# A change to a kernel

A Trainium2 kernel in raw Bass. Each change is traced through the code before it is run; then its result is given, and at the end why.

## The inputs

From the reference program:

~~~python
D_MODEL = 1024
BATCH = 1
SEQ = 256
DEPTH = 2
MEM_LEN = 256
N_EVEN = (DEPTH + 1) // 2
N_ODD = DEPTH // 2
MIX_WIDTH = D_MODEL
A_WIDTH = MIX_WIDTH // 2
A_CONV = 3
B_WIDTH = MIX_WIDTH - A_WIDTH
POOL_WINDOWS = (2, 4, 8, 16)
B_GROUP = B_WIDTH // len(POOL_WINDOWS)
IN_COLS = 3 * A_WIDTH + B_WIDTH
C_CONV = 31
XATTN_HEADS = 4
XATTN_HEAD_DIM = D_MODEL // XATTN_HEADS
D_FF = ((8 * D_MODEL // 3 + 255) // 256) * 256
N_EXPERTS = 8
TOP_K = 2
D_FF_EXPERT = 7 * D_MODEL // 2
EPS = 1e-6
HEAD_DIM = 64
ROPE_DIM = HEAD_DIM // 4
ROPE_THETA = 500000.0
NORM_EPS = 1e-6
NEG_INF = -1e30
FORCE_SCORE = 1e6
MOBA_HEADS = D_MODEL // (2 * HEAD_DIM)
MOBA_BLOCK = 256
MOBA_TOPK = 3
MOBA_QCHUNK = 32
DIFF_HEADS = D_MODEL // (4 * HEAD_DIM)
DIFF_VDIM = 2 * HEAD_DIM
DIFF_QCHUNK = 128
MOBA_W = MOBA_HEADS * HEAD_DIM
DIFF_QK_W = DIFF_HEADS * 2 * HEAD_DIM
DIFF_V_W = DIFF_HEADS * DIFF_VDIM
EVEN_IN = 3 * MOBA_W + 2 * DIFF_QK_W + DIFF_V_W
EVEN_MIX = MOBA_W + DIFF_V_W
def setup_inputs(seed=0):
    out = dict(first_inputs(seed))
    for name, value in second_inputs(seed + 1).items():
        if name != "x":
            out[name + "_2"] = value
    return out
def setup_inputs(seed=0):
    import zlib
    import numpy as np
    out = dict(_drawn_inputs(seed))
    spreads = {}
    factors = {'ev_pool_scale': 3.487,
     'od_ln_g': 2.895,
     'od_ln_b': 3.144,
     'xa_norm': 8.0,
     'xa_norm_mem': 3.671,
     'norm1_g_2': 8.0,
     'norm2_g_2': 4.464,
     'final_g_2': 8.281,
     'ev_lambda_2': 8.0,
     'ev_subln_g_2': 8.0,
     'od_cmp_pos_2': 5.312,
     'od_cmp_b1_2': 52.304,
     'od_cmp_b2_2': 64.0,
     'moe_bg_2': 8.0,
     'moe_be_2': 8.0}
    for name, (base, spread) in spreads.items():
        noise = np.random.default_rng([zlib.crc32(name.encode()), seed]).standard_normal(out[name].shape)
        drawn = base * np.exp(spread * noise) if base else spread * noise
        out[name] = jnp.asarray(drawn.astype(out[name].dtype))
    for name, factor in factors.items():
        out[name] = (out[name] * factor).astype(out[name].dtype)
    return out
~~~

## The kernel

This version passes the check below. Parts that the changes do not touch are left out, as marked.

~~~python
from contextlib import ExitStack
import concourse.bass as bass
import numpy as np
from concourse import mybir
F32 = mybir.dt.float32
I32 = mybir.dt.int32
BF16 = mybir.dt.bfloat16
ALU = mybir.AluOpType
ACT = mybir.ActivationFunctionType
AX = mybir.AxisListType
P = 128
T = 256
TC = T // P
D = 1024
KD = D // P
# ... lines 16 to 23 left out
E2, E2_FF = 16, 256
EG, EPG = 4, 4
HD = 64
MOBA_H, DIFF_H, NSA_H, NSA_KV = 8, 4, 16, 4
# ... lines 28 to 38 left out
def _lay(**parts):
    at = 0
    for name, n in parts.items():
        CONST[name] = (at, n)
        at += n
# ... lines 44 to 50 stand in the diff
HP, QP = P // 2, P // 4
CAPS = [3 * QP if i < PAIRED else HP for i in range(E1)]
# ... lines 53 to 58 left out
GROUP_CAP = 3 * QP
DEAL = 4
GROUP_CAPS = [GROUP_CAP, GROUP_CAP, HP, HP]
GROUP_MOST = [T, T // 2, T // 3, T // 4]
GROUP_MORE = [(g, at, min(P, n - at + 1 & ~1)) for g, (n, cap) in enumerate(zip(GROUP_MOST, GROUP_CAPS)) for at in range(cap, n, P)]
def shape_constants():
    c = np.zeros((P, NCONST), np.float32)
    def put(name, a):
        at, n = CONST[name]
        c[:, at:at + n] = np.asarray(a, np.float32).reshape(P, n)
    p = np.arange(P)
    pos = (np.arange(TC)[None, :] * P + p[:, None])
# ... lines 71 to 76 stand in the diff
    for m in range(P):
        if m % HD < half:
# ... lines 79 to 81 left out
    put("rot", rot)
    for b in range(2):
        put(f"dup{b}", (p[:, None] == p[None, :] % HD + HD * b))
    inv = (np.float32(THETA) ** (-np.arange(0, ROPE, 2, dtype=np.float32) / np.float32(ROPE))).astype(np.float32)
    ang = (np.arange(T, dtype=np.float32)[:, None] * inv[None, :]).astype(np.float32)
# ... lines 87 to 140 left out
        self.b, self.n, self.freed, self.before = b, n, freed, before
# ... lines 142 to 149 left out
def stacked_blocks_kernel(nc, A, consts_dram, counts_dram, slots_dram, out):
    with ExitStack() as ctx:
        def sb(name, shape, dt=F32):
            return ctx.enter_context(nc.sbuf_tensor(name, shape, dt))[:]
# ... lines 154 to 157 left out
        xn = sb("xn", [P, KD, T])
        memT = sb("memT", [P, KD, T])
# ... lines 160 to 167 left out
        ones = sb("ones", [P, P])
        mean_of = sb("mean_of", [P, P])
        roots = sb("roots", [P, 3, 2 * DIFF_H])
# ... lines 171 to 175 left out
        router2 = sb("router2", [P, 2, KD, EG + E2])
        gate_w = sb("gate_w", [P, KD, 3 * NSA_H])
        cmp_w2 = sb("cmp_w2", [P, 2, CMP_F // P, HD])
        rowbias = sb("rowbias", [1, 2, EG + E2])
        b2v = sb("b2v", [1, HD])
        lamrow = sb("lamrow", [1, 4, HD])
        lam = sb("lam", [P, 8])
# ... lines 183 to 188 stand in the diff
        gates = sb("gates", [P, TC, 3 * NSA_H])
        mx = sb("mx", [P, 4, TC])
# ... lines 191 to 219 left out
        PBUF = 4
# ... lines 221 to 240 left out
        slot_no, earlier, token_no = (slot_const[:, 0:T], slot_const[:, T:T + P], slot_const[:, T + P:SLOT_BASE])
# ... lines 242 to 263 left out
        x_group = [xn[:, :, i * GROUP_CAP:(i + 1) * GROUP_CAP] for i in range(2)]
        x_group.append(memT.rearrange("p k t -> p (k t)")[:, D + T:].rearrange("p (k n) -> p k n", k=KD))
        x_group.append(zf[:, at_z + 5 * EG:at_z + 5 * EG + KD * GROUP_CAP].rearrange("p (k n) -> p k n", k=KD))
# ... lines 267 to 272 left out
        g_ith = kT[:, 7, 24:24 + EG * EG].rearrange("p (i g) -> p i g", i=EG)
        g_prod = kT[:, 7, 176:176 + TC * EG * EG].rearrange("p (c i g) -> p c i g", c=TC, i=EG)
# ... lines 275 to 280 stand in the diff
        def ada_acc(a):
            home = sq.rearrange("p k t -> p (k t)") if a.in_sq else att
            return home[:, a.i % 2 * WBLK:(a.i % 2 + 1) * WBLK]
        mixed = xn
        PSB = [ctx.enter_context(nc.psum_tensor(f"bank{b}", [P, 512], F32))[:] for b in range(8)]
        def con(name):
            at, n = CONST[name]
            return const[:, at:at + n]
# ... lines 289 to 297 left out
        bank_full = [sem(f"bank_full{b}") for b in range(8)]
        bank_free = [sem(f"bank_free{b}") for b in range(8)]
# ... lines 300 to 317 left out
        root_ready = sem("root_ready")
# ... lines 319 to 350 left out
        xtok_ready = sem("xtok_ready")
        gather_ready = sem("gather_ready")
        gathered = sem("gathered")
# ... lines 354 to 377 left out
        logits_copied = sem("logits_copied")
# ... lines 379 to 394 left out
        def fill(b, freed=None):
# ... lines 396 to 403 left out
        def fill_turn(freed=None):
            turn_at[0] = (turn_at[0] + 1) % 4
            return fill(turn_at[0], freed)
# ... lines 407 to 435 left out
        def col_load(W, at, n=WBLK, to=0):
            src = W[:, at:at + n].rearrange("(k p) n -> p k n", p=P)
            return lambda b: (kblk(b)[:, :, to:to + n], src)
        def row_load(W, at, n=WBLK, to=0):
# ... lines 440 to 467 left out
        def linear(W, c0, n, done, beside=None, starts=None):
# ... lines 469 to 480 left out
        def token_linear(W, c0, n, done, beside=None):
# ... lines 482 to 493 left out
        def root_of(st, freed, bank=None):
# ... lines 495 to 499 left out
        def norm(h_at, to_xn=True, shifted=False, freed=None, bank=None):
            st = Stage()
            st.h, st.raw = h_at, None
            st.sq = count(sq_ready, 4)
            st.xn = count(xn_ready, KD) if to_xn else None
            st.scaled = count(scaled_ready, KD) if shifted else None
            if freed is None:
                freed = (scaled_ready, st.scaled + KD) if shifted else (xn_ready, st.xn + KD)
            root_of(st, freed, bank)
            sum_of(st)
            return st
# ... lines 511 to 515 left out
        def column_norm(h_at, raw, bank=None):
            st = Stage()
            st.h, st.sq, st.xn, st.scaled = h_at, count(sq_ready, 4), None, None
            root_of(st, (var_ready, counted(var_ready) + 1), bank)
            st.sum, st.added = count(sum_ready, 1), 0
            st.raw, st.raws = raw, count(raw_ready, 4)
            return st
        def raw_units(st, units, banks):
            st.raw_units = [(b, u, [f, fill(bank, f.freed)]) for (b, u, f), bank in zip(units, banks)]
            b, u, fills = st.raw_units[-1]
# ... lines 526 to 693 left out
        def cross(l, h_at, kv, beside, beside_out=None):
# ... lines 695 to 747 left out
        route1.fill = fill_turn()
        route1.n, route1.comb = count(route_ready, 1), counted(comb_ready)
        route1.step, route1.turn = count(route_step, 2), count(logits_copied, 1)
# ... lines 751 to 774 left out
        def four_fills(sem):
            return [fill_turn((sem, count(sem, 1) + 1)) for _ in range(4)]
# ... lines 777 to 809 left out
        twin.sq, twin.xn, twin.scaled = count(sq_ready, 4), count(xn_ready, KD), count(scaled_ready, KD)
        twin.spread = count(spread_ready, 1)
        root_of(twin, (evened, counted(evened) + 2))
        twin.again = fill_turn((h_ready, twin.h + 4))
        count(h_ready, 4)
# ... lines 815 to 824 stand in the diff
            r.slots, r.sort, r.most = count(slots_landed, 16), count(sort_ready, 1), count(most_ready, 1)
            r.take = count(gather_ready, 2)
            st.groups, st.steps, st.blocks_begin = [], [], len(blocks)
            st.sg, st.before, st.paired, st.width = counted(sg_ready), [], False, GROUP_CAP
            st.gather = four_fills(gathered) + four_fills(gathered)
            r.weights_fill, r.weights = fill_turn((weights_ready, count(weights_ready, 1) + 1)), counted(weights_ready)
            r.comb = counted(comb_ready)
            r.pos_fills = [fill_turn((comb_ready, count(comb_ready, 1) + 1)) for _ in range(EG // 2)]
# ... lines 833 to 903 left out
        def rope_linear(W, c0, n, raw=None):
# ... lines 905 to 955 left out
        od2.norm = norm(moe2[0].h, shifted=True, freed=(evened, counted(evened) + 2))
# ... lines 957 to 977 left out
        for st in od2.kv:
# ... lines 979 to 998 left out
        for i, st in enumerate(od2.cmp):
# ... lines 1000 to 1019 left out
        for i, st in enumerate(od2.cmp):
# ... lines 1021 to 1066 left out
        def _(sp):
# ... lines 1068 to 1113 left out
            for st in moe2:
# ... lines 1115 to 1128 left out
                with sp.If(sp.value_load(most2[0:1, st.l:st.l + 1], min_val=0, max_val=T) > GROUP_CAP):
                    for b in blocks[at - SLOTS:at]:
                        released(b)
                    for m, (g, at_slot, w) in enumerate(GROUP_MORE):
                        of = sp.value_load(order2[0:1, st.l * EG + g:st.l * EG + g + 1], min_val=0, max_val=EG - 1)
# ... lines 1134 to 1162 left out
        def _(pe):
            def open_bank(f):
                if f.before is not None:
                    pe.wait_ge(*f.before.freed)
                return PSB[f.b]
# ... lines 1168 to 1181 left out
            def shifted_unit(st, i, ready=None, middle=None):
                b, u, fills = st.raw_units[i]
# ... lines 1184 to 1196 left out
            def raws(st):
                return lambda k: pe.wait_ge(raw_ready, st.raws + k // 2 + 1)
# ... lines 1199 to 1232 left out
            def normed(st):
                return lambda k: pe.wait_ge(xn_ready, st.xn + k + 1)
# ... lines 1235 to 1252 left out
            def pe_mean_squares(st, n=10):
                if n:
                    busy(st.idle, n)
                pe.wait_ge(sum_ready, st.sum + 1)
                ps = open_bank(st.fill)
                for c in range(TC):
                    for j in range(2):
                        mm = nc.tensor.matmul(ps[:, c:c + 1], sq[:, j, c * P:(c + 1) * P], mean_of[:, 0:1],
                                              start=j == 0, stop=j == 1)
                mm.then_inc(bank_full[st.fill.b], 1)
# ... lines 1263 to 1268 left out
            def pe_norm(st, n=10):
                pe_mean_squares(st, n)
                pe_roots(st)
                busy(st.idle, 4 if st.scaled is not None else 2)
# ... lines 1273 to 1390 left out
            def pe_memory_kv(st, of=None):
                def ready(k):
# ... lines 1393 to 1413 left out
            def gate_up(x, of=None):
                landed(x.gate)
                landed(x.up)
                for j, f in enumerate(x.units):
                    ps = open_bank(f)
                    src = xn if of is None or j >= 2 else of.raw
                    ready = None if of is None else {0: raws(of), 2: normed(of)}.get(j)
# ... lines 1421 to 1657 left out
            def scatter_slots(st, ready):
                for f in st.y:
                    pe.wait_ge(*f.freed)
                pe.wait_ge(scatter_ready, ready)
# ... lines 1662 to 1681 left out
            def ada_sums(adas):
                for a in adas:
                    pe.wait_ge(ada_ready, a.n + 1)
                    ps = open_bank(a.fill)
# ... lines 1686 to 1698 stand in the diff
                for c in range(TC):
                    mm = nc.tensor.transpose(PSB[st.fill.b][:, T + c * n:T + (c + 1) * n], logit_rows[0:n, c * P:(c + 1) * P],
                                             ident[0:n, 0:n])
                mm.then_inc(logits_turned, 1)
            def pe_spread(fills, x):
                for u, f in enumerate(fills):
# ... lines 1705 to 1710 left out
            def tokens_by_row(fills, route, n, x=xn):
                for i, f in enumerate(fills):
                    if i == 1:
                        turn_logits(route, n)
                    ps = open_bank(f)
                    for k in range(4):
                        mm = nc.tensor.transpose(ps[:, k * P:(k + 1) * P],
                                                 x[:, i % 2 * 4 + k, i // 2 * P:(i // 2 + 1) * P], ident)
                    mm.then_inc(bank_full[f.b], 1)
            def count_tokens(st, chosen, n):
# ... lines 1721 to 1723 left out
                for i, parts in enumerate(([(earlier, 0)], [(ones[:], 0), (earlier, 1)], [(ones[:], 0), (ones[:], 1)])):
                    for m, (w, c) in enumerate(parts):
                        mm = nc.tensor.matmul(ps[:, i * n:(i + 1) * n], w, chosen[:, c, :],
# ... lines 1727 to 1736 stand in the diff
                pe.wait_ge(gather_ready, r.take + 1)
                for k, f in enumerate(st.gather):
                    ps = open_bank(f)
                    for c in range(TC):
                        mm = nc.tensor.matmul(ps[:, 0:EG * GROUP_CAP].rearrange("p (g n) -> p g n", g=EG),
                                              xn_tok[:, c, k * P:(k + 1) * P], g_take[:, :, c, 0:GROUP_CAP],
# ... lines 1743 to 1783 left out
            def pe_excess(st):
                l = st.l
                done, copied, made = excess_product[l], excess_copied[l], excess_made[l]
                pe.wait_ge(most_ready, st.route.most + 1)
# ... lines 1788 to 1953 left out
            pe.wait_ge(xtok_ready, 4)
# ... lines 1955 to 1998 left out
            def twin_spread():
                pe.wait_ge(root_ready, twin.root + 1)
# ... lines 2001 to 2004 left out
            shifted_unit(twin, 0, raws(twin), twin_means)
            twin_turn()
            shifted_unit(twin, 1, None, twin_spread)
            pe_linear(r[1], xn, normed(twin))
            rotate(r[0], 0)
            pe_linear(r[2], xn, None)
# ... lines 2011 to 2016 stand in the diff
            rotate(r[2], 8)
            scores, rest = pe_maps(ev2.att)
# ... lines 2019 to 2036 left out
            pe.wait_ge(root_ready, ev2.heads.root + 1)
# ... lines 2038 to 2095 left out
                        mm = nc.tensor.matmul(ps[:, at:at + QP], part_hid[:, i, o, fc * P:(fc + 1) * P], con("fold"),
                                              start=True, stop=True)
# ... lines 2098 to 2156 left out
        def _(act):
            def full(f):
                act.wait_ge(bank_full[f.b], f.n)
                return PSB[f.b]
# ... lines 2161 to 2165 left out
            def root(st, n=TC):
                act.wait_ge(var_ready, st.var + 1)
                nc.scalar.activation(roots[:, 1, 0:n], roots[:, 0, 0:n], ACT.Sqrt).then_inc(std_ready, 1)
            def shift_rows(st, shift):
                for k in range(KD):
                    act.wait_ge(scaled_ready, st.scaled + k + 1)
                    nc.scalar.activation(xn[:, k, :], xn[:, k, :], ACT.Identity, bias=shift(k)).then_inc(xn_ready, 1)
            def copy_unit(st, dst, i, scale=None, of=None):
                b, u, f = st.units[i]
                d = dst(i)
                if of is not None and i < 2:
                    act.wait_ge(evened, of.even + i + 1)
# ... lines 2178 to 2180 left out
                if scale is None:
                    nc.scalar.copy(d, ps).then_inc(f.freed[0], 1)
                else:
                    nc.scalar.activation(d, ps, ACT.Copy, scale=scale).then_inc(f.freed[0], 1)
            def copy_shifted(st, to, scale=1.0):
                for i, (b, u, fills) in enumerate(st.raw_units):
                    act.wait_ge(evened, st.even + i + 1)
                    for c, f in enumerate(fills):
                        ins = nc.scalar.activation(to[:, 2 * i + c, :], full(f)[:, 0:T], ACT.Identity, scale=scale,
                                                   bias=shift_out[:, i, c:c + 1])
                    ins.then_inc(fills[0].freed[0], 1)
# ... lines 2192 to 2198 left out
            def act_attention(st, q_unit):
                def exps(j):
                    act.wait_ge(score_ready, st.score + j.i + 1)
                    p = p_att[:, j.i % PBUF]
                    for c in range(TC):
                        ins = nc.scalar.activation(p[:, c, 0:j.W], p[:, c, 0:j.W], ACT.Exp,
                                                   bias=mx[:, j.i % PBUF, c:c + 1], accum_out=den[:, j.i % PBUF, c:c + 1])
# ... lines 2206 to 2213 left out
                def output(j):
                    if j.last:
# ... lines 2216 to 2220 left out
                        nc.scalar.copy(dst, ps).then_inc(mix_ready, 1)
# ... lines 2222 to 2235 left out
            def act_maps(st):
                units = st.units
                def exps(u):
                    for half, f in enumerate(u.late_fill):
                        act.wait_ge(score_ready, st.score + 3 * u.i + half + 1)
                        for s in range(2):
                            at = 4 + 2 * half + s
                            ins = nc.scalar.activation(u.late[half][:, s, :], PSB[f.b][:, s * T:(s + 1) * T], ACT.Exp,
                                                       bias=u.less[:, at:at + 1], accum_out=u.mass[:, at:at + 1])
# ... lines 2245 to 2247 left out
                def turned(u):
                    for r, f in enumerate(u.turn):
                        nc.scalar.copy(u.pT[:, r * 2 * T:(r + 1) * 2 * T], full(f)).then_inc(probT_ready, 1)
                def output(u):
# ... lines 2252 to 2255 left out
                    nc.scalar.copy(dst, ps).then_inc(mix_ready, 1)
# ... lines 2257 to 2278 left out
            def act_gates(units, first=0, last=None, w=T, of=None):
                for i in range(first, len(units) if last is None else last):
                    if of is not None and i < 2:
                        act.wait_ge(evened, of.even + i + 1)
# ... lines 2283 to 2286 left out
            def act_turned(st, x, paired=None):
# ... lines 2288 to 2292 left out
                nc.scalar.copy(hid[:, x.c % 2, :, 0:w], ps[:, 0:HC * at].rearrange("p (j t) -> p j t", j=HC)[:, :, 0:w])\
                    .then_inc(bank_free[x.turn.b], 1)
# ... lines 2295 to 2302 left out
            def copy_places(st, w):
                nc.scalar.copy(scatter[0:w, :], full(st.place)[0:w, 0:T]).then_inc(scatter_ready, 1)
            def act_doubles(st):
                for d, x in enumerate(st.doubles):
# ... lines 2307 to 2314 left out
                    else:
# ... lines 2316 to 2318 left out
                        if x.up_part is not None:
                            act.wait_ge(*x.two.tile[2])
                            act.wait_ge(*x.two.tile[3])
                            nc.scalar.copy(y_upper, PSB[x.two.fill.b][HP:P, :]).then_inc(up_parted, 1)
# ... lines 2323 to 2327 left out
            def copy_triple_y(st):
                y0, y1 = st.y
                full(y0)
                nc.scalar.copy(y_slot[0:3 * QP, 0:512], PSB[y0.b][0:3 * QP, :])
                nc.scalar.copy(y_slot[HP:3 * QP, 512:D], PSB[y0.b][3 * QP:P, :]).then_inc(y_ready, 1)
                nc.scalar.copy(y_upper, full(y1)[HP:P, :]).then_inc(y_halved, 1)
            def act_gathered(st):
                for i, f in enumerate(st.gather):
                    nc.scalar.copy(xn[:, 2 * i:2 * i + 2, 0:st.width],
                                   full(f).rearrange("p (c t) -> p c t", c=2)[:, :, 0:st.width]).then_inc(gathered, 1)
            def act_spread(fills):
# ... lines 2339 to 2354 stand in the diff
            def act_route(st, *parts):
                act.wait_ge(route_step, st.step + 1)
# ... lines 2357 to 2359 left out
            def copy_group_y(x):
                if x.paired:
                    nc.scalar.copy(y_slot[:, 0:512], full(x.y[0])).then_inc(y_ready, 1)
                else:
                    copy_triple_y(x)
# ... lines 2365 to 2380 stand in the diff
                    c0, c1 = x.c
                    if prev is not None:
# ... lines 2383 to 2408 left out
            def act_excess(st):
                l = st.l
                done, copied, made = excess_product[l], excess_copied[l], excess_made[l]
                act.wait_ge(most_ready, st.route.most + 1)
# ... lines 2413 to 2421 stand in the diff
                            nc.scalar.activation(gate_lower[0][0:w, :], PSB[0][0:w, :], ACT.Silu).then_inc(copied, 1)
                            act.wait_ge(done, 9 * m + 4 + 3 * n)
                            nc.scalar.copy(hid[:, 0, :, 0:w], PSB[2].rearrange("p (j t) -> p j t", j=HC)[:, :, 0:w])\
                                .then_inc(copied, 1)
                        act.wait_ge(done, 9 * m + 8)
                        for half in range(2):
                            ins = nc.scalar.copy(y_slot[0:w, half * 512:(half + 1) * 512], PSB[4 + half][0:w, :])
# ... lines 2429 to 2468 left out
            for i in range(4):
# ... lines 2470 to 2475 left out
                for c in range(2):
                    nc.scalar.activation(sg[:, c, :], PSB[f.b][:, c * T:(c + 1) * T], ACT.Sigmoid,
                                         bias=col("od_pw1_b", KD + 2 * i + c)).then_inc(sg_ready, 1)
# ... lines 2479 to 2496 left out
            for st in moe1:
# ... lines 2498 to 2502 left out
                if st.paired:
                    nc.scalar.copy(y_slot[:, 0:512], full(st.y[0])).then_inc(y_ready, 1)
# ... lines 2505 to 2508 left out
            with act.If(act.value_load(order[0:1, E1:E1 + 1], min_val=0, max_val=T) > CAPS[0]):
                for m, (rank, at, w) in enumerate(MORE):
# ... lines 2511 to 2515 left out
                    nc.scalar.copy(scatter[0:w, :], PSB[6][0:w, 0:T]).then_inc(more_placed, 1)
# ... lines 2517 to 2521 left out
                    for half in range(2):
                        act.wait_ge(more_full, m * PER + 4 + HC * N1 + half + 1)
                        nc.scalar.copy(y_slot[0:w, half * 512:(half + 1) * 512], PSB[4 + half][0:w, :]).then_inc(more_y, 1)
# ... lines 2525 to 2527 left out
            nc.scalar.copy(rstd[0:2, :], PSB[twin.fill.b][0:2, T:2 * T]).then_inc(twin_copied, 1)
# ... lines 2529 to 2531 left out
            nc.scalar.activation(lam[0:1, 4:6], lam[0:1, 2:4], ACT.Exp).then_inc(lam_step, 1)
# ... lines 2533 to 2554 left out
            for i, st in enumerate(od2.kv):
# ... lines 2556 to 2558 left out
                for b, c, f in st.vu:
                    nc.scalar.copy(vtok[:, c, i * KW:(i + 1) * KW], full(f)[:, 0:KW]).then_inc(proj_ready, 1)
# ... lines 2561 to 2568 left out
            for i, st in enumerate(od2.cmp):
                for o, f in enumerate(st.pfills):
                    nc.scalar.copy(part_hid[:, i, o, :], full(f)[:, 0:CMP_F]).then_inc(cmp_ready, 1)
            for i, st in enumerate(od2.cmp):
                ps = full(st.hfill)
                for fc in range(CMP_F // P):
                    src, bias = ps[:, 2 * fc * QP:2 * (fc + 1) * QP], col("od_cmp_b1_2", 2 * i + fc)
# ... lines 2576 to 2584 left out
            for i, st in enumerate(od2.cmp):
                ps = full(st.ofill)
                if i == 0:
                    for hb in range(2):
                        half = slice(hb * HD, (hb + 1) * HD)
                        nc.scalar.activation(kcmp[half, :, :, hb, :].rearrange("p c o n -> p o c n"),
                                             ps[half, 0:2 * QP].rearrange("p (o c n) -> p o c n", o=2, c=2),
                                             ACT.Identity, bias=col("cmp_b2k", 0)[half]).then_inc(cmp_ready, 1)
                else:
                    for e in range(2):
                        nc.scalar.activation(vcmp[:, :, e, :], ps[:, 0:2 * HD].rearrange("p (c d) -> p c d", c=2),
                                             ACT.Identity, scale=con("rowhalf")[:, e:e + 1]).then_inc(cmp_ready, 1)
            flat_cmp = p_cmp.rearrange("p c h n -> p (c h n)")
            nc.scalar.copy(flat_cmp, full(od2.by_block)).then_inc(blockwise_ready, 1)
# ... lines 2599 to 2603 left out
            def turned_compressed():
                nc.scalar.copy(pT_cmp.rearrange("p h t -> p (h t)"), full(od2.att.second)).then_inc(csoft_ready, 1)
# ... lines 2606 to 2609 left out
            act.wait_ge(root_ready, final2.root + 1)
            for half in range(2):
                nc.scalar.activation(x_tok[:, 0, half * 512:(half + 1) * 512], full(out_fills[2 * half]), ACT.Copy,
                                     scale=roots[:, 1, 0:1]).then_inc(rows_out[0], 1)
# ... lines 2614 to 2617 left out
        def _(dve):
            steps = [0]
            def step(ins):
                steps[0] += 1
                ins.then_inc(vector_step, 1)
                return steps[0]
            def after(n):
                dve.wait_ge(vector_step, n)
            def chain(ins):
                after(step(ins))
            def full(f):
                dve.wait_ge(bank_full[f.b], f.n)
                return PSB[f.b]
# ... lines 2631 to 2634 left out
            def inv_root(st, n=TC, scale=1.0):
                nc.vector.tensor_scalar(roots[:, 0, 0:n], full(st.fill)[:, 0:n], scale, EPS, ALU.mult, ALU.add)\
                    .then_inc(var_ready, 1)
                mend_root(st, n)
            def mend_root(st, n):
# ... lines 2640 to 2644 left out
                nc.vector.scalar_tensor_tensor(y, a, 1.5, y, ALU.add, ALU.mult).then_inc(root_ready, 1)
# ... lines 2646 to 2689 left out
            def normalise_raw(st, first):
                add_squares(st)
                root = root_rows(st)
                chain(nc.vector.tensor_copy(rstd, root))
                even(first)
                dve.wait_ge(raw_ready, st.raws + 4)
                for u in range(4):
                    at = slice(2 * u, 2 * u + 2)
                    nc.vector.tensor_tensor(xn[:, at, :], st.raw[:, at, :], twice(root), ALU.mult).then_inc(xn_ready, 2)
                dve.wait_ge(xn_ready, st.xn + KD)
            def normalise(st, g, shifted=False, given=None, rooted=False, then=None):
                if rooted:
                    dve.wait_ge(spread_ready, st.spread + 1)
                    root = PSB[st.fill.b][:, T:2 * T]
                else:
                    add_squares(st)
                    root = root_rows(st)
                if given is not None:
                    dve.wait_ge(*given)
                dve.wait_ge(h_ready, st.h)
                for k in range(KD):
                    nc.vector.scalar_tensor_tensor(xn[:, k, :], h[:, k, :], g(k), root, ALU.mult, ALU.mult)\
                        .then_inc(scaled_ready if shifted else xn_ready, 1)
                if then is not None:
                    then(root)
                dve.wait_ge(xn_ready, st.xn + KD)
# ... lines 2716 to 2744 left out
            def dve_attention(st, beside):
                def scores(j):
# ... lines 2747 to 2754 left out
                    ins.then_inc(bank_free[j.s_fill.b], 1)
# ... lines 2756 to 2838 left out
            def gated(st, s):
                x, w = st.steps[s], st.width
                if s >= 2:
                    dve.wait_ge(*st.steps[s - 2].used)
                elif st.before is not None:
                    dve.wait_ge(*st.before)
                for j, f in enumerate(x.units):
# ... lines 2846 to 2848 left out
                    nc.vector.tensor_tensor(hj, sg[:, (x.at + j) % 2, 0:w], ps[:, T:T + w], ALU.mult)\
                        .then_inc(bank_free[f.b], 1)
# ... lines 2851 to 2872 left out
            def triple_first(st, x, weights=None):
# ... lines 2874 to 2876 left out
                tile_product(to[HP:3 * QP, :], c0, x.one, slice(3 * QP, P), 3, weights=weights)\
                    .then_inc(bank_free[x.one.fill.b], 1)
# ... lines 2879 to 2889 left out
            def triple_third(st, x, weights=None):
# ... lines 2891 to 2893 left out
                tile_product(to[HP:3 * QP, :], c1, x.three, slice(QP, HP), 1, weights=weights)\
                    .then_inc(bank_free[x.two.fill.b], 1)
# ... lines 2896 to 2918 left out
            def ada_columns(adas):
                for a in adas:
# ... lines 2921 to 2923 left out
                    nc.vector.tensor_reduce(to, full(a.fill).rearrange("p (j n) -> p j n", n=P), AX.X, ALU.add)\
                        .then_inc(bank_free[a.fill.b], 1)
# ... lines 2926 to 2967 left out
            def dve_route1(st, of):
# ... lines 2969 to 2971 left out
                dve.wait_ge(root_ready, of.root + 1)
                nc.vector.tensor_tensor(v, PSB[f.b][:, T:T + TC * E1].rearrange("p (c n) -> p c n", c=TC),
                                        roots[:, 1, 0:TC].unsqueeze(2).to_broadcast([P, TC, E1]), ALU.mult)\
                    .then_inc(bank_free[f.b], 1)
# ... lines 2976 to 2980 left out
                dve.wait_ge(route_step, st.step + 2)
# ... lines 2982 to 2984 left out
                nc.vector.tensor_copy(kT[:, 7, 0:(TC + 1) * E1], full(f)[:, 0:(TC + 1) * E1]).then_inc(bank_free[f.b], 1)
# ... lines 2986 to 2988 left out
                take_slots(0, CAPS[0], of=first_slot).then_inc(gather_ready, 1)
# ... lines 2990 to 3000 left out
                for src, dst in ((slot_of, slot), (comb[:, :, 0:E1], weight)):
                    for c in range(TC):
                        chain(nc.vector.tensor_tensor(prod, is_ith, src[:, c, :].unsqueeze(1).to_broadcast([P, E1, E1]),
# ... lines 3004 to 3007 left out
                chain(nc.vector.tensor_tensor(prod, is_ith, n_tokens.unsqueeze(1).to_broadcast([P, E1, E1]), ALU.mult))
                chain(nc.vector.tensor_reduce(load_of, prod, AX.X, ALU.add))
# ... lines 3010 to 3022 stand in the diff
                v = flat(5, TC * EG, EPG)
                mg, me = mred[:, 0:TC], mred[:, TC:TC + TC * EG]
                pick(gl, EG, TC, rg, con("before4"))
                nc.vector.tensor_scalar(chosen, rg, 1.0, None, ALU.is_lt).then_inc(route_ready, 1)
                chain(nc.vector.tensor_copy(flat(5, TC, E2), el))
# ... lines 3028 to 3032 left out
                nc.vector.tensor_copy(kT[:, 7, 0:(TC + 1) * EG], full(f)[:, 0:(TC + 1) * EG]).then_inc(bank_free[f.b], 1)
# ... lines 3034 to 3045 left out
                nc.vector.tensor_copy(order2[0:1, layer * EG:(layer + 1) * EG], g_order[0:1]).then_inc(order_ready, 1)
# ... lines 3047 to 3058 left out
                takes(0, GROUP_CAP).then_inc(gather_ready, 1)
# ... lines 3060 to 3062 left out
                dve.wait_ge(route_step, st.step + 2)
                chain(nc.vector.tensor_reduce(mg, eg, AX.X, ALU.add))
                chain(nc.vector.reciprocal(mg, mg))
                chain(nc.vector.tensor_tensor(rg, chosen, mg.unsqueeze(2).to_broadcast([P, TC, EG]), ALU.mult))
                chain(top2(ee, re_, EPG, TC * EG, me, ee))
                gw = flat(2, TC * EG, 1).to_broadcast([P, TC * EG, EPG])
# ... lines 3069 to 3071 left out
                chain(nc.vector.tensor_tensor(ranked, g_ith, g_tokens.unsqueeze(1).to_broadcast(square), ALU.mult))
                chain(nc.vector.tensor_reduce(g_load, ranked, AX.X, ALU.add))
                chain(nc.vector.tensor_scalar(g_load[:, EG - 1:], g_load[:, EG - 1:], float(GROUP_CAP - GROUP_CAPS[-1]), None, ALU.add))
                chain(nc.vector.tensor_reduce(g_most[0:1], g_load[0:1], AX.X, ALU.max))
# ... lines 3076 to 3083 stand in the diff
                dve.wait_ge(weights_ready, r.weights)
                def place_group(x):
# ... lines 3086 to 3088 left out
                def add_group(x):
                    dve.wait_ge(h_ready, x.h)
                    add_chunks(x.out, lambda k: mod[:, l, 5, k:k + 1], ALU.mult)
# ... lines 3092 to 3129 left out
            def dve_excess(st):
                l = st.l
                done, copied, made = excess_product[l], excess_copied[l], excess_made[l]
                dve.wait_ge(most_ready, st.route.most + 1)
# ... lines 3134 to 3161 left out
            def rotary(st, at_chunk, tmp=rot_tmp):
                for i, f in enumerate(st.rots):
                    x = z[:, at_chunk + 2 * i:at_chunk + 2 * i + 2, :]
                    nc.vector.tensor_tensor(tmp, full(f).rearrange("p (c t) -> p c t", c=2), twice(con("sin")),
                                            ALU.mult).then_inc(bank_free[f.b], 1)
# ... lines 3167 to 3220 left out
            root = PSB[norm_mem.fill.b][:, T:2 * T]
            for u in range(4):
                mp = memT[:, 2 * u:2 * u + 2, :]
                nc.vector.tensor_tensor(mp, mp, twice(root), ALU.mult).then_inc(mem_scaled, 1)
# ... lines 3225 to 3297 left out
            root = root_rows(conv)
            for k in range(KD):
                nc.vector.scalar_tensor_tensor(conv_y[:, k, :], conv_y[:, k, :], col("od_ln_g", k), root,
# ... lines 3301 to 3303 left out
            add_squares(norm_moe)
            inv_root(norm_moe)
# ... lines 3306 to 3311 stand in the diff
            chain(nc.vector.scalar_tensor_tensor(twin_mean[:, :, 1], g, 1.0 / D, g, ALU.mult, ALU.mult))
            for st in moe1:
# ... lines 3314 to 3356 left out
            nc.vector.tensor_reduce(lam[0:1, 2:4], prod, AX.X, ALU.add).then_inc(lam_step, 1)
            dve.wait_ge(lam_step, 2)
            for i in range(2):
                last = step(nc.vector.tensor_tensor(lam[0:1, 6 + i:7 + i], lam[0:1, 5:6], lam[0:1, 4:5], ALU.subtract))
            after(last)
            nc.vector.tensor_scalar(lam[0:1, 6:8], lam[0:1, 6:8], -LAMBDA0, None, ALU.add).then_inc(lam_ready, 1)
            ev2_tmp = att[:, 8 * T:10 * T].rearrange("p (c t) -> p c t", c=2)
# ... lines 3364 to 3370 stand in the diff
            scores(ev2.att.units[0])
            probs(ev2.att.units[0])
# ... lines 3373 to 3378 left out
            inv_root(ev2.heads, 2 * DIFF_H, D / P)
# ... lines 3380 to 3407 left out
                last = step(nc.vector.tensor_scalar(g0, g0, con("cmprow")[:, c:c + 1], None, ALU.mult))
# ... lines 3409 to 3440 left out
            dve.wait_ge(root_ready, final2.root + 1)
            for half in range(2):
                nc.vector.tensor_scalar(x_tok[:, 1, half * 512:(half + 1) * 512], full(out_fills[2 * half + 1]),
                                        roots[:, 1, 1:2], None, ALU.mult).then_inc(rows_out[1], 1)
# ... lines 3445 to 3470 left out
~~~

## The check

Each version is built for the chip and then run in the instruction-level simulator with its race detector on. The run must end, and the outputs must be finite and agree with the reference within bounds. A version can fail by a data race, a semaphore race, a deadlock, NaN or inf, wrong values, a read of memory that it has not written, or a refusal by the build. The simulator fills memory that was never written with NaN and refuses most reads of bytes that still belong to an earlier tile. The race detector takes semaphore waits and drains, with what follows from them, as order. Queue order serves between TensorE's matmuls and transposes, except in the row-tile case below; on another engine it does not order a compute instruction's write after an earlier compute instruction's read, whatever the distance. It also counts as data races, when nothing orders them, two engines on one PSUM bank and 32-partition quadrant, reads included; two matmuls from different row tiles of one tiling mode into one bank and quadrant; and two Pool instructions in which different Q7 cores both read or both write the same 16 partitions, the cores being counted from each operand's start partition. A wait on an engine's compute instruction covers its earlier compute instructions. Most reads of SBUF or PSUM bytes last written under another tensor's name are refused, padding included.

## Change 1, to the kernel above

~~~diff
--- before.py
+++ after.py
@@ -44,7 +44,7 @@
     return at
 NCMP_PAD = 16
 NCONST = _lay(ident=P, causal=P, rot=P, dup0=P, dup1=P, cos=T, sin=T, cmpmask=TC * NCMP_PAD,
-              cmprow=TC, before8=64, before4=16, fold=P // 4, rowhalf=2)
+              cmprow=TC, before8=64, before4=16, fold=P // 4, rowhalf=2, quads=P // 4, of_quad=4)
 TOP = 2
 MOST = [T] + [min(T, TOP * T // i) for i in range(1, E1)]
 PAIRED = 5
@@ -71,6 +71,8 @@
     put("ident", np.eye(P))
     put("causal", np.where(p[None, :] <= p[:, None], 0.0, NEG))
     put("fold", p[:, None] % (P // 4) == np.arange(P // 4)[None, :])
+    put("quads", p[:, None] // DEAL == np.arange(P // 4)[None, :])
+    put("of_quad", p[:, None] % DEAL == np.arange(DEAL)[None, :])
     put("rowhalf", p[:, None] // NCMP_PAD % 2 == np.arange(2)[None, :])
     rot = np.zeros((P, P))
     half = ROPE // 2
@@ -183,6 +185,8 @@
         cs = sb("cs", [P, KD])
         mod = sb("mod", [P, 2, 6, KD])
         scol = sb("scol", [P, 2, 2, KD])
+        shift_dealt = sb("shift_dealt", [P, 2, KD])
+        route_shift = sb("route_shift", [P, EG + E2])
         logit = sb("logit", [P, TC, EG + E2])
         rt = sb("rt", [P, 6, TC, 16])
         comb = sb("comb", [P, TC, E2])
@@ -275,6 +279,7 @@
         g_order, g_load = kT[:, 7, 232:232 + EG], kT[:, 7, 236:236 + EG]
         comb_by = kT[:, 7, 224:224 + TC * EPG].rearrange("p (c n) -> p c n", c=TC)
         order_f = kT[:, 7, 128:128 + E1 + 1]
+        shift_parts = rt[:, 4:6].rearrange("p i c n -> p (i c n)").rearrange("p (b l k r) -> p b l k r", b=4, l=2, r=DEAL)
         raw_shifted = att[:, 0:KD * (T + 2)].rearrange("p (k t) -> p k t", k=KD)
         def flat(i, g, n):
             return rt[:, i].rearrange("p c n -> p (c n)")[:, 0:g * n].rearrange("p (g n) -> p g n", g=g)
@@ -815,10 +820,12 @@
         def experts(l, h_at):
             st = Stage()
             st.l = l
-            st.norm = norm(h_at, shifted=True)
+            st.norm = column_norm(h_at, memT)
+            st.norm.g = lambda k: scol[:, l, 1, k:k + 1]
             st.route = r = Stage()
             r.fill = fill_turn()
             r.n, r.step, r.turn = count(route_ready, 1), count(route_step, 2), count(logits_copied, 1)
+            r.shift_fill = fill_turn()
             st.xtok = four_fills(xtok_ready)
             r.xtok = counted(xtok_ready)
             r.sort_fill = fill_turn()
@@ -1686,13 +1693,11 @@
                     for j in range(WBLK // P):
                         mm = nc.tensor.transpose(ps[:, j * P:(j + 1) * P], ada_acc(a)[:, j * P:(j + 1) * P], ident)
                     mm.then_inc(bank_full[a.fill.b], 1)
-            def pe_route(st, W, n, ready, bias=None, x=xn):
+            def pe_route(st, W, n, ready, x):
                 ps = open_bank(st.fill)[0:n, 0:T]
                 for k in range(KD):
                     ready(k)
-                    mm = nc.tensor.matmul(ps, W[:, k, :], x[:, k, :], start=k == 0, stop=bias is None and k == KD - 1)
-                if bias is not None:
-                    mm = nc.tensor.matmul(ps, bias, ones[0:1, :].unsqueeze(1).to_broadcast([1, TC, P]), start=False, stop=True)
+                    mm = nc.tensor.matmul(ps, W[:, k, :], x[:, k, :], start=k == 0, stop=k == KD - 1)
                 mm.then_inc(bank_full[st.fill.b], 1)
             def turn_logits(st, n):
                 pe.wait_ge(logits_copied, st.turn + 1)
@@ -1727,10 +1732,16 @@
                                               start=m == 0, stop=m == len(parts) - 1)
                 mm.then_inc(bank_full[st.sort_fill.b], 1)
             def pe_experts(st):
-                pe_norm(st.norm)
                 r = st.route
-                pe_route(r, router2[:, st.l], EG + E2, normed(st.norm), rowbias[:, st.l, :])
-                tokens_by_row(st.xtok, r, EG + E2)
+                n = EG + E2
+                ps = open_bank(r.shift_fill)[:, 0:n]
+                for k in range(KD):
+                    nc.tensor.matmul(ps, mod[:, st.l, 3, k:k + 1].to_broadcast([P, P]), router2[:, st.l, k, :],
+                                     start=k == 0, stop=False)
+                nc.tensor.matmul(ps, ones[0:1, :], rowbias[:, st.l, :], start=False, stop=True)                    .then_inc(bank_full[r.shift_fill.b], 1)
+                pe_route(r, router2[:, st.l], n, raws(st.norm), x=memT)
+                pe_mean_squares(st.norm, 0)
+                tokens_by_row(st.xtok, r, n, memT)
                 count_tokens(r, flat(4, TC, EG), EG)
                 busy(st.norm.idle, 7)
                 pe.wait_ge(xtok_ready, r.xtok)
@@ -2011,6 +2022,9 @@
             rotate(r[1], 4)
             pe.wait_ge(lam_ready, 1)
             ps = open_bank(ev2.lam_fill)
+            for b in range(4):
+                nc.tensor.matmul(ps[b * QP:(b + 1) * QP, 8:8 + 2 * KD], con("quads"),
+                                 shift_parts[:, b].rearrange("p l k r -> p (l k r)"), start=True, stop=True)
             nc.tensor.matmul(ps[:, 0:2], ones[0:1, :], lam[0:1, 6:8], start=True, stop=True)\
                 .then_inc(bank_full[ev2.lam_fill.b], 1)
             pe_linear(r[3], xn, None)
@@ -2339,16 +2353,16 @@
                 for u, f in enumerate(fills):
                     nc.scalar.copy(z[:, 2 * u:2 * u + 2, :], full(f).rearrange("p (c t) -> p c t", c=2))\
                         .then_inc(comb_ready, 1)
-            def act_tokens_by_row(fills, of=None):
+            def act_tokens_by_row(fills, of, deal=False):
                 for i, f in enumerate(fills):
                     to = xn_tok[:, i // 2, i % 2 * 512:(i % 2 + 1) * 512]
-                    if of is None:
+                    act.wait_ge(root_ready, of.root + 1)
+                    if deal:
                         dealt_to = xn_tok[:, i // 2, :].rearrange("q (k r p) -> q k p r", r=DEAL, p=P)
                         features = [slice(0, KD // DEAL // 2), slice(KD // DEAL // 2, KD // DEAL)][i % 2]
-                        nc.scalar.copy(dealt_to[:, features], full(f).rearrange("q (k p r) -> q k p r", r=DEAL, p=P))\
-                            .then_inc(xtok_ready, 1)
+                        nc.scalar.activation(dealt_to[:, features], full(f).rearrange("q (k p r) -> q k p r", r=DEAL, p=P),
+                                             ACT.Copy, scale=roots[:, 1, i // 2:i // 2 + 1]).then_inc(xtok_ready, 1)
                     else:
-                        act.wait_ge(root_ready, of.root + 1)
                         nc.scalar.activation(to, full(f), ACT.Copy, scale=roots[:, 1, i // 2:i // 2 + 1]).then_inc(xtok_ready, 1)
             def copy_logits(st, n):
                 nc.scalar.copy(logit_rows[0:n, :], full(st.fill)[0:n, 0:T]).then_inc(logits_copied, 1)
@@ -2365,16 +2379,17 @@
             def act_experts(st):
                 squares(st.norm, h)
                 act.dma_start(slot_const, slots_dram).then_inc(slots_landed, 16)
+                copy_logits(st.route, EG + E2)
                 root(st.norm)
-                shift_rows(st.norm, lambda k: mod[:, st.l, 3, k:k + 1])
-                copy_logits(st.route, EG + E2)
-                act_tokens_by_row(st.xtok)
+                act_tokens_by_row(st.xtok, st.norm, True)
                 act_route(st.route, flat(0, TC, EG), flat(1, TC * EG, EPG))
                 for k, f in enumerate(st.gather):
                     ps = full(f)
-                    nc.scalar.copy(xn[:, k, 0:2 * GROUP_CAP], ps[:, 0:2 * GROUP_CAP])
-                    nc.scalar.copy(x_group[2][:, k, :], ps[:, 2 * GROUP_CAP:3 * GROUP_CAP])
-                    nc.scalar.copy(x_group[3][:, k, :], ps[:, 3 * GROUP_CAP:4 * GROUP_CAP]).then_inc(gathered, 1)
+                    shift = shift_dealt[:, st.l, k:k + 1]
+                    nc.scalar.activation(xn[:, k, 0:2 * GROUP_CAP], ps[:, 0:2 * GROUP_CAP], ACT.Identity, bias=shift)
+                    nc.scalar.activation(x_group[2][:, k, :], ps[:, 2 * GROUP_CAP:3 * GROUP_CAP], ACT.Identity, bias=shift)
+                    nc.scalar.activation(x_group[3][:, k, :], ps[:, 3 * GROUP_CAP:4 * GROUP_CAP], ACT.Identity, bias=shift)\
+                        .then_inc(gathered, 1)
                 act_spread(st.route.pos_fills)
                 prev = None
                 for x in st.groups:
@@ -2413,9 +2428,9 @@
                 with act.If(act.value_load(most2[0:1, l:l + 1], min_val=0, max_val=T) > GROUP_CAP):
                     for m, (g, at, w) in enumerate(GROUP_MORE):
                         act.wait_ge(done, 9 * m + 1)
-                        for i in range(4):
-                            ins = nc.scalar.copy(xn[:, 2 * i:2 * i + 2, 0:w],
-                                                 PSB[i].rearrange("p (c t) -> p c t", c=2)[:, :, 0:w])
+                        for k in range(KD):
+                            ins = nc.scalar.activation(xn[:, k, 0:w], PSB[k // 2][:, k % 2 * T:k % 2 * T + w], ACT.Identity,
+                                                       bias=shift_dealt[:, l, k:k + 1])
                         ins.then_inc(copied, 1)
                         for n in range(2):
                             act.wait_ge(done, 9 * m + 3 + 3 * n)
@@ -3010,13 +3025,17 @@
                 chain(nc.vector.tensor_scalar(load_of[:, PAIRED:], load_of[:, PAIRED:], float(CAPS[0] - CAPS[-1]), None, ALU.add))
                 chain(nc.vector.tensor_reduce(order_f[:, E1:], load_of, AX.X, ALU.max))
                 nc.vector.tensor_copy(order[0:1, E1:], order_f[0:1, E1:]).then_inc(excess_ready, 1)
-            def dve_route2(st, layer):
+            def dve_route2(st, layer, of):
                 f = st.fill
                 n = EG + E2
                 dve.wait_ge(logits_turned, st.turn + 1)
                 src = PSB[f.b][:, T:T + TC * n].rearrange("p (c n) -> p c n", c=TC)
                 gl, el = logit[:, :, 0:EG], logit[:, :, EG:n]
-                nc.vector.tensor_copy(logit[:], src).then_inc(bank_free[f.b], 1)
+                dve.wait_ge(root_ready, of.root + 1)
+                for c in range(TC):
+                    ins = nc.vector.scalar_tensor_tensor(logit[:, c, :], src[:, c, :], roots[:, 1, c:c + 1], route_shift,
+                                                         ALU.mult, ALU.add)
+                ins.then_inc(bank_free[f.b], 1)
                 freed(f)
                 eg, ee = flat(0, TC, EG), flat(1, TC * EG, EPG)
                 rg, re_, chosen = flat(2, TC, EG), flat(3, TC * EG, EPG), flat(4, TC, EG)
@@ -3076,8 +3095,10 @@
                 nc.vector.tensor_copy(most2[0:1, layer:layer + 1], g_most[0:1]).then_inc(most_ready, 1)
             def dve_experts(st):
                 l, r = st.l, st.route
-                normalise(st.norm, lambda k: scol[:, l, 1, k:k + 1], shifted=True)
-                dve_route2(r, l)
+                n = EG + E2
+                nc.vector.tensor_copy(route_shift, full(r.shift_fill)[:, 0:n]).then_inc(bank_free[r.shift_fill.b], 1)
+                inv_root(st.norm)
+                dve_route2(r, l, st.norm)
                 f = r.weights_fill
                 nc.vector.tensor_copy(place_weight, full(f)[:, 0:4 * EG].rearrange("p (g i e) -> p g i e", g=EG, i=2))\
                     .then_inc(weights_ready, 1)
@@ -3306,6 +3327,12 @@
             dve_route1(route1, norm_moe)
             ada_scales(0)
             ada_scales(1)
+            for l in range(2):
+                for k in range(KD // DEAL):
+                    step(nc.vector.tensor_tensor(shift_parts[:, :, l, k, :],
+                                                 mod[:, l, 3, k * DEAL:(k + 1) * DEAL].unsqueeze(2).to_broadcast([P, 4, DEAL]),
+                                                 con("of_quad").unsqueeze(1).to_broadcast([P, 4, DEAL]), ALU.mult))
+            after(steps[0])
             g = col("final_norm", 0, KD)
             chain(nc.vector.tensor_tensor(twin_scale, scol[:, 0, 0, :], g, ALU.mult))
             chain(nc.vector.tensor_scalar(twin_mean[:, :, 0], g, 0.0, 1.0 / D, ALU.mult, ALU.add))
@@ -3364,7 +3391,8 @@
             rotary(ev2.ropes[0], 0, ev2_tmp)
             rotary(ev2.ropes[1], 4, ev2_tmp)
             f = ev2.lam_fill
-            nc.vector.tensor_copy(lam[:, 0:2], full(f)[:, 0:2]).then_inc(bank_free[f.b], 1)
+            nc.vector.tensor_copy(shift_dealt.rearrange("p l k -> p (l k)"), full(f)[:, 8:8 + 2 * KD])
+            nc.vector.tensor_copy(lam[:, 0:2], PSB[f.b][:, 0:2]).then_inc(bank_free[f.b], 1)
             freed(f)
             rotary(ev2.ropes[2], 8, ev2_tmp)
             scores, probs, rest = dve_maps(ev2.att)
~~~

### Trace

1. The hunks in order.
   - Constants gain `quads` (32 columns) and `of_quad` (4).
   - SBUF gains `shift_dealt` [128,2,8] and `route_shift` [128,20]. `shift_parts` is a view of `rt[:, 4:6]`.
   - `experts` replaces `norm(h_at, shifted=True)` with `column_norm(h_at, memT)`, sets `g`, and takes one more turn fill, `shift_fill`.
   - `pe_route` loses its bias matmul. `pe_experts` makes a shift row, routes from `memT`, then calls `pe_mean_squares(st.norm, 0)`.
   - The `lam_fill` bank gets four quadrant matmuls in columns 8 to 23.
   - ACT: `act_tokens_by_row` scales by the root; `act_experts` drops `shift_rows`, and the gather copies and excess copies add `shift_dealt`.
   - DVE: `dve_route2` scales and shifts the logits; `dve_experts` drops `normalise` and calls `inv_root`. Eight products fill `shift_parts`, and `shift_dealt` is copied out of PSUM.

2. Constant shapes. `put("quads", ...)` gives 128x32 against n = P // 4 = 32, and `of_quad` gives 128x4 against 4. Both are appended at the end, so older offsets stay. The new SBUF is 64 + 80 bytes plus 144 bytes of constants per partition, which is small.

3. Is the view the right size? `rt[:, 4:6]` holds 2 x 2 x 16 = 64 elements, and b4 x l2 x k2 x r4 = 64. It closes.

4. Does the dealing match the shift? The dealt tokens put feature 512k + 4p + r at chunk 4k + r, partition p. In `mod`, that feature is partition 4(p % 32) + r, chunk 4k + p // 32. The product stores mod[q, l, 3, 4k + b] where q % 4 == r, and `quads` sums over q // 4 == j. Output partition 32b + j therefore receives q = 4j + r of chunk 4k + b. First trip: p = 0, r = 0, k = 0 gives q = 0, chunk 0. Middle: p = 70, r = 2, k = 1 gives b = 2, j = 6, q = 26, chunk 6, which is feature 794 = 512 + 280 + 2. Last: p = 127, r = 3, k = 1 gives q = 127, chunk 7. The values agree.

5. PSUM flags in the `lam_fill` bank. Each quadrant matmul has `start=True` in its own 32-partition quadrant, and then `ps[:, 0:2]` starts again over all four. The Trainium skill's PSUM page states that a first matmul clears the written bits over the bank but leaves data it does not write. Columns 8 to 23 keep their values, and nothing accumulates on them. All row positions start at 0, so no differing row tile appears.

6. Order for `shift_parts`. DVE writes the eight products, and `after(steps[0])` waits for them. PE reads after `pe.wait_ge(lam_ready, 1)`, raised by a later DVE instruction. Before the write, `rt[:, 4]` was the route-1 operand of PE's count; `dve_route1` took that count's result through `full(f)`, so the read had ended. Users of `rt` inside unprinted lines between the two points cannot be checked here.

7. Order for `shift_dealt`. The DVE copy precedes the copy that raises `bank_free`, then `freed(f)` follows. ACT reads it after `full(f)` of a gather fill, and PE opens that gather only after `gather_ready` from a later DVE instruction. It is ordered.

8. Router algebra. The row is sum of mod times W plus `rowbias`, equal in every partition because the stationary operand is broadcast. Logits become raw·W times root plus `route_shift`, given raw = h times g. `scalar_tensor_tensor` has one PSUM tensor input and one SBUF one, which is legal. `route_shift` is written by the first DVE copy; before its read DVE passes `root_ready`, raised by a later DVE instruction. It is written before use and waited for.

9. `memT` reuse. `x_group[2]` starts at column 1280 of `memT`, and the gather copies write it after PE's transposes of `memT` have produced the token rows. The gather matmuls wait for xtok, so the overwrite follows the reads.

10. The norm protocol. Removed: `normalise(st.norm, ..., shifted=True)`. Its printed body runs `add_squares(st)`, `root_rows(st)`, waits on `h_ready`, writes `xn` with `scaled_ready`, then waits on `xn_ready`. The xn and scaled waits leave together with `shift_rows`, and `column_norm` sets both counts to None, so they balance. The question left is who raises `sum_ready`.

11. The counting side: `column_norm` does `st.sum, st.added = count(sum_ready, 1), 0`, so one increment is owed. The waiting side: `pe.wait_ge(sum_ready, st.sum + 1)` in `pe_mean_squares`. PE's matmul there reads `sq[:, j]` for j = 0, 1 only, while ACT produces four square pieces (`count(sq_ready, 4)`), so a DVE summation must come between. The printed callers show it as `add_squares`: `normalise`, `normalise_raw`, and the pair `add_squares(norm_moe)` / `inv_root(norm_moe)`. The new `dve_experts` has only the `route_shift` copy and `inv_root(st.norm)`.

12. Could `inv_root` make the sum? Its first statement is the `tensor_scalar` reading `full(st.fill)`, a wait for `bank_full` of the mean-square fill. It adds no squares. Could generic code do so while h is being added? `st.raw` and `st.added` suggest that unprinted helper code writes the raw products and may advance partial sums, but both normal forms still have an explicit `add_squares`. The body of `add_squares` and the callers before `dve_experts` are left out, so this rests on the printed pairs.

13. The run by hand, l = 0. ACT issues the squares. PE builds the shift row, routes from `memT`, then stops at `sum_ready >= st.sum + 1`. DVE copies `route_shift`, then waits in `inv_root` for `bank_full` of `st.norm.fill`, which only PE's mean squares raise. ACT copies logits and waits in `root` for `var_ready`, which DVE raises after that wait. All three stand still.

14. `raw_ready` is also owed four times per layer with no printed writer in these hunks. The `raw is None` field in `norm` suggests that shared code dispatches on it; the writer lies in left-out lines.

15. Weighing: the dealing, bank flags and shift orders close. The finding is the summation removed with `normalise`, with no printed replacement. It would stop PE, DVE and ACT on every schedule before any wrong value could reach an output. The forecast is a deadlock in the first expert block of the second half, with the remaining doubt in the unseen helpers.

Verdict before the run: it deadlocks (chance of passing: 24 in 100).

### Result

The version passed the check. It also gave the right result on a Trainium2 chip.

## Why change 1 passed

A near version failed with a data race:

~~~text
PsumBankConflict: PSUM bank conflict (core 0): Activation READ(bank1) and the earlier DVE READ(bank1) both use PSUM bank 1, partitions 0-31, and nothing orders them: the earlier instruction is DVE instruction #1169 and engine Activation is only synchronized with DVE instructions through #1166.
Prior Instruction I-19779 : DVE TensorCopy wait:S[bank_full1]>=83 out=[dt.float32@route_shift_set:[[20, 128], [1, 20]]] in=[dt.float32@bank1_set+296:[[512, 128], [1, 20]]] 
Current Instruction I-16149 : ACT TensorCopy wait:S[bank_full1]>=83 out=[dt.float32@sq_set+768:[[2048, 20], [1, 256]]] in=[dt.float32@bank1_set:[[512, 20], [1, 256]]]  update:S[logits_copied]++1
~~~

From that version to this one:

~~~diff
--- before.py
+++ after.py
@@ -826,4 +826,5 @@
             r.fill = fill_turn()
             r.n, r.step, r.turn = count(route_ready, 1), count(route_step, 2), count(logits_copied, 1)
+            r.shift_fill = fill_turn()
             st.xtok = four_fills(xtok_ready)
             r.xtok = counted(xtok_ready)
@@ -1693,6 +1694,6 @@
                         mm = nc.tensor.transpose(ps[:, j * P:(j + 1) * P], ada_acc(a)[:, j * P:(j + 1) * P], ident)
                     mm.then_inc(bank_full[a.fill.b], 1)
-            def pe_route(st, W, n, ready, x, opened=False):
-                ps = (PSB[st.fill.b] if opened else open_bank(st.fill))[0:n, 0:T]
+            def pe_route(st, W, n, ready, x):
+                ps = open_bank(st.fill)[0:n, 0:T]
                 for k in range(KD):
                     ready(k)
@@ -1734,10 +1735,10 @@
                 r = st.route
                 n = EG + E2
-                ps = open_bank(r.fill)[:, T + TC * n:T + (TC + 1) * n]
+                ps = open_bank(r.shift_fill)[:, 0:n]
                 for k in range(KD):
                     nc.tensor.matmul(ps, mod[:, st.l, 3, k:k + 1].to_broadcast([P, P]), router2[:, st.l, k, :],
                                      start=k == 0, stop=False)
-                nc.tensor.matmul(ps, ones[0:1, :], rowbias[:, st.l, :], start=False, stop=True)
-                pe_route(r, router2[:, st.l], n, raws(st.norm), x=memT, opened=True)
+                nc.tensor.matmul(ps, ones[0:1, :], rowbias[:, st.l, :], start=False, stop=True)                    .then_inc(bank_full[r.shift_fill.b], 1)
+                pe_route(r, router2[:, st.l], n, raws(st.norm), x=memT)
                 pe_mean_squares(st.norm, 0)
                 tokens_by_row(st.xtok, r, n, memT)
@@ -3096,5 +3097,5 @@
                 l, r = st.l, st.route
                 n = EG + E2
-                nc.vector.tensor_copy(route_shift, full(r.fill)[:, T + TC * n:T + (TC + 1) * n])
+                nc.vector.tensor_copy(route_shift, full(r.shift_fill)[:, 0:n]).then_inc(bank_free[r.shift_fill.b], 1)
                 inv_root(st.norm)
                 dve_route2(r, l, st.norm)
~~~

The riskiest new access is DVE's early read of the shift row while ACT copies the logits. Here `r.shift_fill = fill_turn()` follows `r.fill = fill_turn()`, and `turn_at[0] = (turn_at[0] + 1) % 4` gives the row the neighbouring bank. PE signals that bank's own `bank_full`, and DVE's copy raises its `bank_free`. DVE touches the logits bank only after `dve.wait_ge(logits_turned, st.turn + 1)`. PE raises that after `pe.wait_ge(logits_copied, st.turn + 1)`, so ACT's read has ended.

The near version put the row at `T + TC * n` = 296 of the logits bank. Its message names exactly this pair: the DVE copy from `bank1_set+296` into `route_shift_set`, and the ACT copy of [20, 256] from `bank1_set` that updates `logits_copied`. Both waited for `bank_full1` >= 83, and nothing ordered one against the other. Disjoint columns and two reads do not help. The rule is in the message and in the Trainium skill's PSUM page: two engines on one bank and 32-partition quadrant collide, reads included.

The norm also completes: the run ended, so `sum_ready` and `raw_ready` were raised for the new `column_norm`.

The trace in hindsight. The forecast was wrong. Steps 11 to 13, and step 15 which rests on them, went wrong: "The new `dve_experts` has only the `route_shift` copy and `inv_root(st.norm)`" was taken to mean that nobody makes the sum. That every sum needs a call of `add_squares` beside `inv_root` was assumed, not shown. `column_norm` sets `st.sum, st.added = count(sum_ready, 1), 0` together with `st.raw` and `st.raws`, a record for work done in pieces elsewhere. Step 14 noticed that `raw_ready` too had no writer in the hunks, which pointed the same way: the change moves the stage to an existing form of norm whose producers need no new line in `dve_experts`. The passing version has neither fault.

Step 8 checked the algebra and the order of `route_shift` but never asked which bank `full(r.shift_fill)` reads while ACT runs `copy_logits`. The two adjacent `fill_turn()` calls answer it.

Step 6 calls `rt[:, 4]` the route-1 operand, which no printed line states. Steps 1 and 6 count eight products into `shift_parts`; the loops over `range(2)` and `range(KD // DEAL)`, with `KD // DEAL` = 2, make four, of 16 elements per partition each.

To carry over. When a change adds a small PSUM result read by a second engine, check which bank and quadrant it shares with reads on another engine, even at disjoint columns. When a stage moves to an existing constructor, read the fields it sets before calling its signal missing.
